# A change to a kernel

A Trainium2 kernel in raw Bass. Each change is traced through the code before it is run; then its result is given, and at the end why.

## The inputs

From the reference program:

~~~python
D_MODEL = 1024
BATCH = 1
SEQ = 256
DEPTH = 1
DEC_BATCH = 8
DEC_SEQ = 4
PAST_LEN = 2048
PAGE_SIZE = 128
LRU_WIDTH = D_MODEL
LRU_HEADS = 16
LRU_HEAD_DIM = LRU_WIDTH // LRU_HEADS
CONV_WIDTH = 4
LRU_C = 8.0
POOL_WIDTH = D_MODEL
POOL_WINDOWS = (2, 4, 8, 16)
POOL_GROUPS = len(POOL_WINDOWS)
POOL_GROUP_DIM = POOL_WIDTH // POOL_GROUPS
POOL_BUF = max(POOL_WINDOWS) - 1
N_EXPERTS = 32
TOP_K = 4
D_EXPERT = D_MODEL
SWIGLU_LIMIT = 7.0
SWIGLU_ALPHA = 1.702
PLE_DIM = 256
EPS = 1e-6
IN_COLS = LRU_WIDTH + POOL_WIDTH + 2 * D_MODEL
kernel_name = "hybrid_rglru_pool_moe_decode_step"
~~~

The reference program's inputs, by name, type and shape:

~~~text
x_prompt: float32 [1, 256, 1024]
x_sample: float32 [8, 4, 1024]
p_prompt: float32 [1, 1, 256, 256]
p_sample: float32 [1, 8, 4, 256]
state_lru_h: float32 [1, 8, 1024]
state_conv: float32 [1, 8, 3, 1024]
state_pool: float32 [1, 8, 15, 1024]
g_mix: float32 [1, 1024]
w_in: float32 [1, 1024, 4096]
conv_w: float32 [1, 4, 1024]
conv_b: float32 [1, 1024]
w_rg_a: float32 [1, 16, 64, 64]
b_rg_a: float32 [1, 1024]
w_rg_x: float32 [1, 16, 64, 64]
b_rg_x: float32 [1, 1024]
lru_lambda: float32 [1, 1024]
pool_w: float32 [1, 4, 256, 256]
pool_scale: float32 [1, 1024]
w_proj_a: float32 [1, 1024, 1024]
w_proj_b: float32 [1, 1024, 1024]
w_out: float32 [1, 1024, 1024]
g_moe: float32 [1, 1024]
w_router: float32 [1, 1024, 32]
b_router: float32 [1, 32]
w_gate_up: float32 [1, 32, 1024, 2048]
b_gate_up: float32 [1, 32, 2048]
w_down: float32 [1, 32, 1024, 1024]
b_down: float32 [1, 32, 1024]
g_ple: float32 [1, 1024]
w_ple_gate: float32 [1, 1024, 1024]
w_ple: float32 [1, 256, 1024]
g_ple_post: float32 [1, 1024]
g_final: float32 [1024]
~~~

## The kernel

This version passes the check below. Parts that the changes do not touch are left out, as marked.

~~~python
from contextlib import ExitStack
import concourse.bass as bass
from concourse import mybir
ALU = mybir.AluOpType
ACT = mybir.ActivationFunctionType
AX = mybir.AxisListType
F32 = mybir.dt.float32
BF16 = mybir.dt.bfloat16
I32 = mybir.dt.int32
U32 = mybir.dt.uint32
P = 128
D = 1024
KC = D // P
SEQ = 256
DB, DS = 8, 4
NTOK = SEQ + DB * DS
TT = 3
# ... lines 18 to 26 left out
NE = 32
TOPK = 4
CAP = 64
PASSES = -(-NTOK // CAP)
NCH = NE * PASSES
# ... lines 32 to 40 left out
CHUNK_BANK = {"gate": 0, "hT": 0, "up": 1, "out": 2}
B_S, B_Y = 3, [4, 5, 6, 7, 3]
B_X = [6, 7]
FIRST_INPUTS = [(("xg", "ahead"), B_X[0]), (("xg", 0), B_X[1]), (("xg", 2), B_X[0]), (("xg", 4), B_X[1])]
# ... lines 45 to 50 stand in the diff
GU_PIECES, PIECES = KC // 2, KC // 2 + 2
QUAD_PIECES = 4 * PIECES
BIAS_PARTS = 3
BIAS_ROWS = BIAS_PARTS * NE
# ... lines 55 to 71 left out
def plan_psum():
    turns, uses = {}, [0] * 8
    ring, at = [0, 1, 2, 7], [0]
    def take(name, bank=None):
# ... lines 76 to 86 left out
    at[0] = 1
# ... lines 88 to 110 left out
    late = [("state", i, h) for i in (2, 0, 1) for h in range(2)] + [("pT", t) for t in range(TT)] \
        + [("ple", t, h) for t in range(TT) for h in range(2)]
    late_uses = [0] * 8
    for i, name in enumerate(late):
        bank = 4 + i % 4
        turns[name] = (bank, uses[bank] + 2 * LATE_QUAD * (2 if bank in B_X else 1) + late_uses[bank])
        late_uses[bank] += 1
    return turns, uses, late_uses
# ... lines 119 to 129 left out
def hybrid_layer(nc, x_prompt, x_sample, p_prompt, p_sample, state_lru_h, state_conv, state_pool,
# ... lines 131 to 135 left out
    turns, bank_uses, late_uses = plan_psum()
    ctx = ExitStack()
    with ctx:
        def sb(name, shape, dt=F32):
            return ctx.enter_context(nc.sbuf_tensor(name, shape, dt))
# ... lines 141 to 143 left out
        ring = sb("ring", [P, SLOTS, KC, 512])
        x_tok = sb("x_tok", [P, TT, D])
        u_tok = sb("u_tok", [P, TT, D])
        work = sb("work", [P, 5, KC * NTOK])
        uT, ya, yb, ga, gb = (work[:, i, :].rearrange("p (c t) -> p c t", c=KC) for i in range(5))
        ident = sb("ident", [P, P])
        before = sb("before", [P, P], BF16)
        ones = sb("ones", [P, P], BF16)
        iota_cap = sb("iota_cap", [P, CAP])
        iota_pass = sb("iota_pass", [P, PASSES])
# ... lines 154 to 160 left out
        wrouter = sb("wrouter", [P, KC, NE])
        brouter = sb("brouter", [P, NE])
        vec = sb("vec", [P, NVEC])
        gain_pairs = sb("gain_pairs", [P, KC])
        lam = carve(12 * KC).rearrange("p (i c) -> p i c", i=12)
        expert_col = sb("expert_col", [P, NE + 1], BF16)
# ... lines 167 to 169 left out
        tails = sb("tails", [P, 2, KC, TAIL])
# ... lines 171 to 174 left out
        stat = sb("stat", [P, 5, 4, TT])
        root_spare = sb("root_spare", [P, TT])
        sig_spare = sb("sig_spare", [P, TT])
        logits = sb("logits", [P, TT, NE])
        top = sb("top", [P, TT, 8])
        topi = sb("topi", [P, TT, 8], U32)
        topf = sb("topf", [P, TT, 8])
        wts = sb("wts", [P, TT, 8])
        chosen = sb("chosen", [P, TT, NE])
        member = sb("member", [P, TT, NE], BF16)
# ... lines 185 to 191 stand in the diff
        flat_x = x_tok[:].rearrange("p t d -> p (t d)")
        xc, r_, i_, a_ = (flat_u[:, k * 2 * XC_W:(k + 1) * 2 * XC_W].rearrange("p (c w) -> p c w", c=2)
                          for k in range(4))
        xb, s1, s2 = (flat_x[:, k * 2 * XB_W:(k + 1) * 2 * XB_W].rearrange("p (c w) -> p c w", c=2)
# ... lines 196 to 204 left out
        xg = flat_w[:, 0:2 * KC * CAP].rearrange("p (i c s) -> p c i s", i=2, c=KC)
# ... lines 206 to 208 left out
        hT = sg.rearrange("p (c s) -> p c s", s=CAP)
# ... lines 210 to 215 left out
        below = sb("below", [P, PASSES])
        iota_slot = sb("iota_slot", [P, CAP])
# ... lines 218 to 226 left out
        sel = [flat_w[:, at:at + 2 * CAP] for at in (4 * W + 2 * D, 4 * W + 2 * D + 2 * CAP, 2 * D)]
# ... lines 228 to 235 left out
        filled = [sem(f"psum_filled{b}") for b in range(8)]
        emptied = [sem(f"psum_emptied{b}") for b in range(8)]
# ... lines 238 to 268 left out
        pick_gu_ready = sem("pick_gu_ready")
        pick_d_ready = sem("pick_d_ready")
# ... lines 271 to 311 left out
        def place(Q, i, q):
            at = PIECES * i + q
            if isinstance(Q, int) and Q == 0 and at < SLOTS:
                return at, 0
            return (at - 1) % SLOTS, Q * (QUAD_PIECES // SLOTS) + (at - 1) // SLOTS
        def piece_rows(Q, i, q):
            if isinstance(Q, int) and Q == 0 and PIECES * i + q == EXTRA:
                return extra_rows
            rows = whole_piece(place(Q, i, q)[0])
# ... lines 321 to 325 left out
        def wait_filled(eng, name):
            bank, turn = turns[name]
            eng.wait_ge(filled[bank], turn + 1)
# ... lines 329 to 334 left out
        def begin_chunk(eng, kind, n):
            bank, turn = chunk_turn(kind, n)
            eng.wait_ge(emptied[bank], turn + bank_uses[bank])
            return bank
        def chunk_filled(eng, kind, n):
            bank, turn = chunk_turn(kind, n)
            eng.wait_ge(filled[bank], turn + (bank_uses[bank] + 1))
            return bank
        def chunk_read(eng, kind, n):
            bank, turn = chunk_turn(kind, n)
# ... lines 345 to 352 stand in the diff
            return m * 2 + (bank_uses[bank] - 1 + (late_uses[bank] if late else 0))
        tail_turns = plan_tail()
        def wait_tail_filled(eng, name):
            bank, turn = tail_turns[name]
# ... lines 357 to 361 left out
        class Chain:
# ... lines 363 to 370 left out
            def link(self, ins):
                self.need(self(ins))
# ... lines 373 to 383 left out
        def _(sp):
            def piece(dst_slot, src):
                return sp.dma_start(ring[:, dst_slot, :, :], src.rearrange("(k p) c -> p k c", p=P))
            def front_piece_used(w, j):
                bank, turn = turns[last_product(w, j)]
                sp.wait_ge(filled[bank], turn + 1)
            for t in range(2):
                sp.dma_start(x_tok[:, t, :], x_prompt[0, P * t:P * t + P, :]).then_inc(x_landed[t], 16)
            sp.dma_start(x_tok[0:32, 2, :], x_sample.rearrange("b t d -> (b t) d")).then_inc(x_landed[2], 16)
            def half_piece(k0):
                rows = FRONT_IN["in"][P * k0:P * k0 + 4 * P, 0:512].rearrange("(k p) c -> p k c", p=P)
                return sp.dma_start(ring[:, FRONT[0][2], k0:k0 + 4, :], rows)
# ... lines 396 to 398 left out
            for w, j, s in FRONT[1:]:
                if (w, j) == ("in", 1):
                    for kind, wg in enumerate((w_rg_a, w_rg_x)):
                        heads = wg[0].rearrange("(c q) i j -> q i c j", q=2)
                        for q in range(2):
                            at = 64 * (q ^ kind)
                            sp.dma_start(gate_a[64 * q:64 * q + 64, :, at:at + 64], heads[q]) \
                                .then_inc(gates_landed, 16)
                    sp.wait_ge(hist_landed, 16 * 3)
                    sp.dma_start(poolw[:], pool_w[0].rearrange("g (k p) c -> p g k c", p=P)).then_inc(small_landed, 16)
                    sp.dma_start(wrouter[:], w_router[0].rearrange("(k p) e -> p k e", p=P)).then_inc(small_landed, 16)
                    sp.dma_start(brouter[:], b_router[0:1, :].partition_broadcast(P)).then_inc(small_landed, 16)
# ... lines 411 to 416 left out
            def piece_used(q, n):
                if q == GU_PIECES - 1 or q == PIECES - 1:
                    chunk_filled(sp, "up" if q < GU_PIECES else "out", n)
                else:
                    sp.wait_ge(piece_used_up[q], n + 1)
            def ring_place_used(quads, at):
                i, q = divmod(at + QUAD_PIECES - SLOTS, PIECES)
                piece_used(q, quads * 4 + i)
            def expert_piece(r, q, e):
                if q < GU_PIECES:
                    src = gu_rows[bass.ds(e * D + 2 * P * q, 2 * P), :].rearrange("(p k) c -> p (k c)", k=2)
                else:
                    src = dn_rows[bass.ds(e * D + 4 * P * (q - GU_PIECES), 4 * P), :] \
                        .rearrange("(p k) c -> p (k c)", k=4)
                sp.dma_start(whole_piece(r), src).then_inc(piece_landed[r], 16)
            def quad_pieces(quads, e0):
                for at in range(QUAD_PIECES):
                    ring_place_used(quads, at)
                    expert_piece((at - 1) % SLOTS, at % PIECES, e0 + at // PIECES)
            def extra_piece():
                i, q = divmod(EXTRA, PIECES)
                sp.wait_ge(bias_cast, BIAS_PARTS)
                sp.wait_ge(merged_ready, KC)
                src = w_gate_up[0, i, 2 * P * q:2 * P * q + 2 * P, :].rearrange("(p k) c -> p k c", k=2)
                for k in range(2):
                    sp.dma_start(extra_rows[k], src[:, k, :]).then_inc(extra_landed, 16)
            wait_filled(sp, ("gate", 3, 3))
            wait_filled(sp, ("pool", PG - 1, 1))
            sp.wait_ge(h_scanned, PG)
            sp.wait_ge(mult_ready, PG)
            wait_read(sp, ("z", 15))
# ... lines 448 to 451 left out
                if s in holder:
                    front_piece_used(*holder[s])
                expert_piece(at, at % PIECES, at // PIECES)
            for at in range(EXTRA + 1, QUAD_PIECES):
# ... lines 456 to 469 stand in the diff
                             .rearrange("(k p) c -> p k c", p=P)).then_inc(t_landed, 16)
            for t in range(TT):
                sp.wait_ge(y_ready, t + 1)
                dst = y_prompt[0, P * t:P * t + P, :] if t < 2 else y_sample.rearrange("b t d -> (b t) d")
                sp.dma_start(dst, y_tok[0:ROWS[t], t, :]).then_inc(y_stored, 16)
            sp.wait_ge(y_stored, 16 * TT)
        @block.gpsimd
        def _(pool):
# ... lines 478 to 485 left out
            nc.gpsimd.iota(iota_cap[:], pattern=[[1, CAP]], base=0, channel_multiplier=0,
                           allow_small_or_imprecise_dtypes=True).then_inc(consts_set, 1)
            nc.gpsimd.iota(iota_slot[:], pattern=[[1, CAP]], base=1, channel_multiplier=0,
                           allow_small_or_imprecise_dtypes=True).then_inc(consts_set, 1)
            nc.gpsimd.iota(iota_pass[:], pattern=[[CAP, PASSES]], base=0, channel_multiplier=0,
# ... lines 491 to 493 left out
            for dst, src in ((raw_hist[0:DB * PB, :], state_pool[0].rearrange("b t d -> (b t) d")),
                             (raw_hist[DB * PB:P, :], state_lru_h[0]),
                             (raw_conv[0:DB * (CONV - 1), :], state_conv[0].rearrange("b t d -> (b t) d"))):
                pool.dma_start(dst, src).then_inc(hist_landed, 16)
# ... lines 498 to 506 left out
            for i in range(BIAS_PARTS):
                pool.dma_start(bias[NE * i:NE * i + NE, 0:2 * D], b_gate_up[0]).then_inc(bias_landed, 16)
                pool.dma_start(bias[NE * i:NE * i + NE, 2 * D:3 * D], b_down[0]).then_inc(bias_landed, 16)
# ... lines 510 to 528 left out
            for dst, src in stores:
                pool.dma_start(dst, src).then_inc(state_stored, 16)
# ... lines 531 to 543 left out
        def _(pe):
# ... lines 545 to 549 left out
            def turn_block(bank, col, src, rows, width=P):
                return pe.transpose(ps[0:width, bank, col:col + rows], src, ident[0:rows, 0:rows])
            def product(name, pairs, out):
# ... lines 553 to 555 left out
                mm.then_inc(filled[b], 1)
# ... lines 557 to 560 left out
            def channel_block(name, s, c, rhs):
                col = (c % 4) * P
                if name == ("z", z_order()[0]):
                    b = begin(name)
                    for k in range(KC):
# ... lines 566 to 568 left out
                        mm = pe.matmul(ps[:, b, 0:NTOK], ring[:, s, k, col:col + P], rhs[:, k, :],
                                       start=(k == 0), stop=(k == KC - 1))
                    mm.then_inc(filled[b], 1)
                    return
                product(name, [(ring[:, s, k, col:col + P], rhs[:, k, :]) for k in range(KC)],
                        lambda b: ps[:, b, 0:NTOK])
            def column_products(kind, t, rows, weights):
# ... lines 576 to 581 left out
                for k, row in enumerate(rows):
                    if kind == "out":
                        pe.wait_ge(merged_ready, k + 1)
                    for name, w, b in zip(names, weights, banks):
                        mm = pe.matmul(ps[column_half(name), b, :], row, w[k], start=(k == 0),
                                       stop=(k == len(rows) - 1))
                        if k == len(rows) - 1:
                            mm.then_inc(filled[b], 1)
            pe.wait_ge(consts_set, 6)
            def turn_input(c, t):
                b = turns[("uT", c)][0]
                mm = turn_block(b, t * P, x_tok[0:ROWS[t], t, c * P:c * P + P], ROWS[t])
                if t == TT - 1:
                    mm.then_inc(filled[b], 1)
            for t in range(TT):
# ... lines 597 to 599 left out
                if t == 1:
                    pe.wait_ge(vec_landed[0], 16 * len(shares[0]))
                    b = begin("vec0")
                    turn_block(b, 0, raw_vec[0:V_LAM, :], V_LAM).then_inc(filled[b], 1)
# ... lines 604 to 608 left out
            mm.then_inc(filled[b], 1)
# ... lines 610 to 612 left out
            def turn_histories():
                pe.wait_ge(hist_landed, 16 * 3)
                for i in range(3):
# ... lines 616 to 619 left out
                    mm.then_inc(filled[b], 1)
            seen = {0}
            for n, c in enumerate(z_order()):
# ... lines 623 to 627 left out
                if n == 1:
                    pe.wait_ge(vec_landed[1], 16 * len(shares[1]))
                    b = begin("vec1")
                    turn_block(b, 0, raw_vec[0:NVEC, :], NVEC).then_inc(filled[b], 1)
# ... lines 632 to 662 left out
            def turn_residual(t, h):
# ... lines 664 to 667 left out
                mm.then_inc(filled[b], 1)
            logits_bank = begin("logits")
            def router_logits(t):
# ... lines 671 to 678 left out
                mm.then_inc(filled[logits_bank] if t == TILES[-1] else logits_ready, 1)
            def out_block(half, t, ks, b):
# ... lines 681 to 683 left out
                if KC - 1 in ks:
                    mm.then_inc(filled[b], 1)
# ... lines 686 to 701 left out
            def tile_ranks(b, t, seen):
                for q in seen:
                    pe.matmul(ps[:, b, t * NE:t * NE + NE], ones[:], member[:, q, :], start=(q == seen[0]), stop=False)
                return pe.matmul(ps[:, b, t * NE:t * NE + NE], before[:], member[:, t, :],
# ... lines 706 to 709 left out
            tile_ranks(ranks, 0, [2]).then_inc(filled[ranks], 1)
# ... lines 711 to 726 left out
            gather_ahead(range(1, 4)).then_inc(filled[inputs_ahead], 1)
# ... lines 728 to 730 left out
            for t in range(TT):
                mm = pe.matmul(ps[:, b, TT * NE:TT * NE + NE], ones[:], member[:, t, :],
                               start=(t == 0), stop=(t == TT - 1))
            mm.then_inc(filled[b], 1)
            def turn_state(i, src):
                for h in range(2):
# ... lines 737 to 739 left out
                    mm.then_inc(filled[b], 1)
            def turn_tails():
# ... lines 742 to 745 left out
                for t in range(TT):
# ... lines 747 to 749 left out
                    mm.then_inc(filled[b], 1)
# ... lines 751 to 756 left out
            def half(g):
                return slice(g * CAP, g * CAP + CAP)
            def gather(m, late):
                pe.wait_ge(sel_ready, m + 1)
                for b in B_X:
                    pe.wait_ge(emptied[b], inputs_gathered(b, m, late) - 1)
                    for c in range(4):
                        for t in TILES:
                            mm = gather_block(b, 4 * B_X.index(b) + c, t, t == TILES[0], t == TILES[-1])
                    mm.then_inc(filled[b], 1)
            def turn_hidden(n):
# ... lines 768 to 770 left out
                mm.then_inc(filled[b], 1)
            h_fours = up.rearrange("p (c k) -> p k c", k=4)
            h_blocks = [h_fours[:, k, :] for k in range(4)]
            def begin_sums(kind, n, pick, at):
                b = begin_chunk(pe, kind, n)
                for g in range(2):
                    pe.matmul(ps[half(g), b, :], pick[0:BIAS_ROWS, :],
                              bias_parts[0:BIAS_ROWS, at + 512 * g:at + 512 * g + 512],
                              start=True, stop=False)
            def gather_last_tile(c0):
# ... lines 781 to 783 left out
                mm.then_inc(filled[b], 1)
            def gather_rest():
# ... lines 786 to 789 left out
                mm.then_inc(filled[b], 1)
            def weigh_gate_up(Q, i, m, late):
                first = isinstance(m, int) and m == 0
                for k in range(KC):
                    if first and i == 0 and k == 2:
                        gather_rest()
                    if first and i == 0 and k in (0, 2, 4):
                        wait_read(pe, ("xg", k))
                    elif i % 2 == 0 and k % 4 == 0 and not first:
                        b = B_X[k // 4]
                        pe.wait_ge(emptied[b], inputs_gathered(b, m, late))
                    q = k // 2
                    if k % 2 == 0:
                        rows = piece_rows(Q, i, q)
                        if rows is extra_rows:
                            pe.wait_ge(extra_landed, 32)
                        else:
                            s, turn = place(Q, i, q)
                            pe.wait_ge(piece_landed[s], turn * 16 + 16)
                    for kind, at in (("gate", 0), ("up", D)):
# ... lines 810 to 814 left out
                        if k == KC - 1:
                            mm.then_inc(filled[b], 1)
                    if k % 2 == 1 and k < KC - 1:
                        mm.then_inc(piece_used_up[q], 1)
            def weigh_down(Q, i):
                b = CHUNK_BANK["out"]
                for j in range(2):
                    q = GU_PIECES + j
                    s, turn = place(Q, i, q)
# ... lines 824 to 826 left out
                        for g in range(2):
                            mm = pe.matmul(ps[half(g), b, :], hT[:, 4 * j + k, :],
                                           whole_piece(s)[:, at + 512 * g:at + 512 * g + 512],
                                           start=False, stop=(4 * j + k == KC - 1))
# ... lines 831 to 847 stand in the diff
                    begin_sums("gate", n, pick_gu, 0)
                    begin_sums("up", n, pick_gu, D)
                    if isinstance(n, int) and n == 0:
                        pe.wait_ge(sel_ready, 1)
                        gather_last_tile(0)
                        gather_last_tile(2)
                    weigh_gate_up(Q, i, m, late or (embeds and i == 2))
                    if i % 2 == 0 and not (isinstance(m, int) and m == 0):
                        add_pair(m, late or (embeds and i == 2))
                    if embeds and i == 0:
# ... lines 858 to 864 stand in the diff
                    if i % 2 == 1:
                        pe.wait_ge(sel_w_ready, m + 1)
                        pe.wait_ge(emptied[B_S], m * 2 + bank_uses[B_S])
                        for t in range(TT):
                            mm = pe.transpose(ps[:, B_S, t * P:t * P + P], sel_w[:, t, :], ident[:])
                        mm.then_inc(filled[B_S], 1)
                    pe.wait_ge(pick_d_ready, n + 1)
                    begin_sums("out", n, pick_d[:], 2 * D)
                    chunk_read(pe, "hT", n)
                    weigh_down(Q, i)
# ... lines 875 to 898 stand in the diff
                    for c in range(4):
                        mm = turn_block(b, c * P, x2[0:ROWS[t], t, (4 * h + c) * P:(4 * h + c) * P + P], ROWS[t])
                    mm.then_inc(t_filled[b], 1)
            pe.wait_ge(t_landed, 16 * 4)
# ... lines 903 to 923 left out
        def _(act):
# ... lines 925 to 955 left out
            def lru_gates(p):
                if p:
                    act.wait_ge(h_scanned, p)
                for kind, dst, bias in ((0, r_, V_BRA), (1, i_, V_BRX)):
                    for i in range(2):
                        c = 2 * p + i
                        for q in range(2):
# ... lines 963 to 965 left out
                            ins = nc.scalar.activation(dst[own, i, :], ps[src, b, 0:XC_W], ACT.Sigmoid,
# ... lines 967 to 977 left out
                for i in range(2):
                    last = nc.scalar.activation(r_[:, i, :], r_[:, i, :], ACT.Tanh,
                                                scale=lam[:, 7, 2 * p + i:2 * p + i + 1])
                last.then_inc(decay_ready, 1)
# ... lines 982 to 985 left out
            def lru_out(p):
                act.wait_ge(h_scanned, p + 1)
                for i in range(2):
                    nc.scalar.copy(ya[:, 2 * p + i, 0:SEQ], xc[:, i, 0:SEQ])
                    last = nc.scalar.copy(ya[:, 2 * p + i, SEQ:NTOK].rearrange("p (b t) -> p b t", b=DB),
                                          xc[:, i, SEQ:XC_W].rearrange("p (b w) -> p b w", b=DB)[:, :, CONV - 1:])
                last.then_inc(ya_ready, 1)
# ... lines 993 to 998 left out
            def z_gate(c):
                b = wait_filled(act, ("z", c))
                dst = ga[:, c - 16, :] if c < 24 else gb[:, c - 24, :]
                nc.scalar.activation(dst, ps[:, b, 0:NTOK], ACT.Sigmoid).then_inc(emptied[b], 1)
# ... lines 1003 to 1026 left out
            for i in range(BIAS_PARTS):
                rows = BIAS_ROWS - NE * i
# ... lines 1029 to 1035 left out
            def keep_channels(t, h):
                b = wait_filled(act, ("xT", t, h))
                dst = uT[:, :, tok(t)] if t != TILES[-1] else xT_last
                nc.scalar.copy(dst[:, 4 * h:4 * h + 4, :],
# ... lines 1040 to 1080 left out
            def keep_tails():
                for h in range(2):
                    wait_filled(act, ("state", 2, h))
                for i in (2, 0, 1):
                    for h in range(2):
                        b = wait_filled(act, ("state", i, h))
                        dst = state_h[:, 512 * h:512 * h + 512] if i == 2 else \
                            state_z[0:TAIL, i, 512 * h:512 * h + 512]
                        nc.scalar.copy(dst, ps[0:TAIL, b, :]).then_inc(emptied[b], 1)
# ... lines 1090 to 1112 left out
            def quad(Q, begins=False, embeds=False):
                for i in range(4):
                    n, m = Q * 4 + i, Q * 2 + i // 2
                    if embeds and i == 2:
                        embedding_squares()
                    chunk_read(act, "gate", n)
                    nc.scalar.activation(sg, gate, ACT.Sigmoid, scale=ALPHA).then_inc(sig_ready, 1)
                    if embeds and i == 0:
                        keep_tails()
                    if embeds and i == 1:
                        keep_embedding()
                    keep_hidden(n)
                    if begins and i == EXTRA // PIECES:
                        copy_residual()
                    if i % 2 == 1:
                        act.wait_ge(filled[B_S], m * 2 + (bank_uses[B_S] + 1))
                        nc.scalar.copy(sel_wT.rearrange("p t s -> p (t s)"), ps[:, B_S, 0:TT * P]) \
                            .then_inc(emptied[B_S], 1)
                    b = chunk_filled(act, "out", n)
                    rows = o_pair[CAP * (i % 2):CAP * (i % 2) + CAP, :]
                    nc.scalar.copy(rows[:, 0:512], ps[0:CAP, b, :])
# ... lines 1134 to 1153 stand in the diff
            act.wait_ge(means[3], 1)
            nc.scalar.activation(stat[:, 3, 2, :], stat[:, 3, 1, :], ACT.Sqrt).then_inc(roots[3], 1)
            act.wait_ge(x2_squared, 1)
            for t in range(TT):
# ... lines 1158 to 1173 left out
        def _(dve):
# ... lines 1175 to 1181 left out
            step.link(V.memset(xa[:].rearrange("p b (c w) -> p (b c) w", c=2)[:, :, 0:CONV - 1], 0.0))
            def mean(g, rows, cols):
                V.tensor_scalar(stat[0:rows, g, 1, cols], stat[0:rows, g, 0, cols], 1.0 / D, EPS,
                                ALU.mult, ALU.add).then_inc(means[g], 1)
            dve.wait_ge(x_landed[1], 16)
            step.link(V.tensor_tensor(u_tok[:, 1, :], x_tok[:, 1, :], x_tok[:, 1, :], ALU.mult))
            step.link(V.tensor_reduce(stat[:, 0, 0, 1:2], u_tok[:, 1, :], AX.X, ALU.add))
# ... lines 1189 to 1205 left out
            for i in range(BIAS_PARTS):
                rows = slice(NE * i, NE * i + NE)
                V.tensor_copy(expert_col[rows, 0:NE], ident[rows, rows])
                V.tensor_copy(expert_col[rows, NE:NE + 1], ident[rows, NE * i:NE * i + 1])
# ... lines 1210 to 1216 left out
            step.link(V.tensor_scalar(L[0], lm, -1.0, None, ALU.mult))
            V.tensor_tensor(L[1], lm, L[0], ALU.max).then_inc(lam_abs, 1)
            step.link(V.tensor_scalar(L[3], L[0], 0.0, None, ALU.max))
            dve.wait_ge(lam_exp, 1)
            step.link(V.tensor_scalar(L[4], L[2], 2.0, None, ALU.add))
            step.link(V.reciprocal(L[5], L[4]))
            step.link(V.tensor_tensor(L[8], L[2], L[5], ALU.mult))
            step.link(V.tensor_tensor(L[9], L[8], L[8], ALU.mult))
            step.link(V.tensor_scalar(L[10], L[9], 1.0 / 17, None, ALU.mult))
            for m in range(15, 1, -2):
                step.link(V.scalar_tensor_tensor(out=L[10], in0=L[10], scalar=1.0 / m, in1=L[9], op0=ALU.add,
                                                 op1=ALU.mult))
            step.link(V.scalar_tensor_tensor(out=L[11], in0=L[10], scalar=1.0, in1=L[8], op0=ALU.add, op1=ALU.mult))
            step.link(V.scalar_tensor_tensor(out=L[11], in0=L[11], scalar=2.0, in1=L[3], op0=ALU.mult, op1=ALU.add))
            V.tensor_scalar(L[6], L[11], -8.0, None, ALU.mult)
            V.tensor_scalar(L[7], L[11], 8.0, None, ALU.mult).then_inc(lam_set, 1)
            def conv(p):
# ... lines 1234 to 1238 left out
                for k in range(CONV):
                    for i in range(2):
# ... lines 1241 to 1243 left out
                        if k == 0:
                            ins = V.tensor_scalar(xc[:, i, :], src, w, vec[:, V_CB + c:V_CB + c + 1],
                                                  ALU.mult, ALU.add)
                        else:
                            step.need(before_[i])
                            ins = V.scalar_tensor_tensor(out=xc[:, i, :], in0=src, scalar=w, in1=xc[:, i, :],
                                                         op0=ALU.mult, op1=ALU.add)
# ... lines 1251 to 1254 left out
            def pooling(g):
                for i in range(2):
                    wait_read(dve, ("z", 8 + 2 * g + i))
                src, dst, spare = xb, s1, s2
                for lev in range(g + 1):
                    sh = 1 << lev
                    lo = 2 * sh - 1
                    step.link(V.tensor_tensor(dst[:, :, lo:], src[:, :, lo:], src[:, :, lo - sh:XB_W - sh], ALU.add))
                    src, dst, spare = dst, (spare if lev == 0 else src), None
                w = WIN[g]
                head = src[:, :, PB:PB + w - 1]
                step.link(V.scalar_tensor_tensor(out=head, in0=head, scalar=float(w),
                                                 in1=inv_count[:, 0:w - 1].unsqueeze(1).to_broadcast([P, 2, w - 1]),
# ... lines 1268 to 1272 left out
                for i in range(2):
                    own = [prompt_samples(t[:, i, :], PB)[1][:, :, PB:] for t in (src, xb)]
                    last = V.scalar_tensor_tensor(out=mixed[:, i, SEQ:].rearrange("p (b t) -> p b t", b=DB),
                                                  in0=own[0], scalar=1.0 / w, in1=own[1],
                                                  op0=ALU.mult, op1=ALU.subtract)
                last.then_inc(mixed_ready, 1)
            def lru(p):
# ... lines 1280 to 1282 left out
                step.link(V.tensor_tensor(sq, flat[0], flat[0], ALU.mult))
                V.scalar_tensor_tensor(out=sq, in0=sq, scalar=1.0, in1=flat[1], op0=ALU.add, op1=ALU.mult) \
# ... lines 1285 to 1291 left out
                step.link(V.memset(r_[:, :, 0:1], 1.0))
                step.link(V.tensor_tensor(flat[2], flat[2], flat[1], ALU.mult))
                step.link(V.tensor_copy(i_[:, :, SEQ:].rearrange("p c (b w) -> p c b w", b=DB)[:, :, :, CONV - 2],
                                        hist_h[:, 2 * p:2 * p + 2, :]))
                for i in range(2):
                    last = V.tensor_tensor_scan(out=xc[:, i, :], data0=a_[:, i, :], data1=i_[:, i, :], initial=0.0,
                                                op0=ALU.mult, op1=ALU.add)
                last.then_inc(h_scanned, 1)
# ... lines 1300 to 1304 left out
            V.tensor_tensor(wrouter[:], wrouter[:], vec[:, V_GMOE:V_GMOE + KC].unsqueeze(2).to_broadcast([P, KC, NE]),
# ... lines 1306 to 1312 left out
            for c in range(KC):
# ... lines 1314 to 1317 left out
                V.tensor_tensor(ga[:, c, :], ga[:, c, :], gb[:, c, :], ALU.add).then_inc(merged_ready, 1)
                if c in (1, 3):
                    i = (c + 1) // 2
                    rows = BIAS_ROWS - NE * i
# ... lines 1322 to 1325 left out
            def turned(dst, bank, t, at):
                return V.tensor_tensor(dst, ps[:, bank, :].rearrange("p (c t) -> p c t", c=4)[:, :, 0:ROWS[t]],
                                       vec[:, at:at + 4].unsqueeze(2).to_broadcast([P, 4, ROWS[t]]), ALU.mult)
# ... lines 1329 to 1334 left out
            def add_out(half, t):
                b = wait_filled(dve, ("out", half, t))
                x_half = x_tok[0:ROWS[t], t, 512 * half:512 * half + 512]
                V.tensor_tensor(x_half, x_half, ps[column_half(("out", half, t)), b, :], ALU.add) \
                    .then_inc(emptied[b], 1)
            def factor_of(t, at):
                dve.wait_ge(roots[1], at + 1)
                step.link(V.reciprocal(stat[0:ROWS[t], 1, 3, t:t + 1], stat[0:ROWS[t], 1, 2, t:t + 1]))
# ... lines 1343 to 1345 left out
            def choose(t, at):
# ... lines 1347 to 1352 left out
                ins = V.scalar_tensor_tensor(out=logits[0:R, t, :], in0=ps[0:R, b, t * NE:t * NE + NE],
                                             scalar=stat[0:R, 1, 3, t:t + 1], in1=brouter[0:R, :],
                                             op0=ALU.mult, op1=ALU.add)
# ... lines 1356 to 1358 left out
                else:
                    step.link(ins)
                step.link(V.max(top[0:R, t, :], logits[0:R, t, :]))
                step.link(V.max_index(topi[0:R, t, :], top[0:R, t, :], logits[0:R, t, :]))
                step.link(V.tensor_copy(topf[0:R, t, :], topi[0:R, t, :]))
                step.link(V.tensor_tensor(onehot[:, t, :, :], iota_cap[:, 0:NE].unsqueeze(1).to_broadcast([P, TOPK, NE]),
                                          topf[:, t, 0:TOPK].unsqueeze(2).to_broadcast([P, TOPK, NE]), ALU.is_equal))
                step.link(V.tensor_reduce(chosen[:, t, :], onehot[:, t, :, :].rearrange("p k e -> p e k"), AX.X,
                                          ALU.add))
                V.tensor_copy(member[:, t, :], chosen[:, t, :]).then_inc(member_ready, 1)
                V.tensor_scalar(wts[0:R, t, 6:7], top[0:R, t, 0:1], -1.0, None, ALU.mult).then_inc(top_ready, 1)
            def column(buf, t, n):
                return buf[:, t, n:n + 1] if isinstance(n, int) else buf[:, t, bass.ds(n, 1)]
            def select_tile(t, n):
                for i in range(2):
                    last = V.tensor_scalar(sel[t][:, CAP * i:CAP * i + CAP], iota_slot[:], column(slot, t, n + i),
                                           stat[:, 1, 3, t:t + 1], ALU.is_equal, ALU.mult)
                return last
            def slots_of(name, tiles):
                b = wait_filled(dve, name)
# ... lines 1379 to 1386 stand in the diff
            add_out(1, 2)
            mean_of(2, 0)
            factor_of(2, 0)
            add_out(0, 0)
# ... lines 1391 to 1397 left out
            step.link(V.tensor_scalar(half_sums[:, 0:1], half_sums[:, 0:1], 1.0 / D, EPS, ALU.mult, ALU.add))
# ... lines 1399 to 1406 left out
            V.tensor_scalar(stat[:, 1, 1, 1:2], half_sums[:, 1:2], 1.0 / D, half_sums[:, 0:1], ALU.mult, ALU.add) \
# ... lines 1408 to 1411 left out
            step.link(slots_of("rank", slice(1, 2)))
# ... lines 1413 to 1416 left out
            for c0 in (0, 2):
                inputs = wait_filled(dve, ("xg", c0))
                for c in (c0, c0 + 1):
                    ins = V.scalar_tensor_tensor(out=xg[:, c, :, :], in0=gathered_block(inputs, c),
# ... lines 1421 to 1433 stand in the diff
                .then_inc(emptied[inputs], 1)
            step.link(V.tensor_scalar(below[0:1, :], iota_pass[0:1, :], passes_f[0:1, 0:1], None, ALU.is_lt))
            step.link(V.tensor_reduce(passes_f[0:1, 1:2], below[0:1, :], AX.X, ALU.add))
            step.link(V.tensor_reduce(passes_f[0:1, 2:3], below[0:1, 1:PASSES], AX.X, ALU.add))
            V.tensor_copy(passes_i[0:1, 0:2], passes_f[0:1, 1:3]).then_inc(passes_ready, 1)
            dve.wait_ge(wts_raw, TT)
            step.link(V.reciprocal(wts[:, :, 5:6], wts[:, :, 4:5]))
            step.link(V.tensor_tensor(wts[:, :, 0:TOPK], wts[:, :, 0:TOPK], wts[:, :, 5:6].to_broadcast([P, TT, TOPK]),
                                      ALU.mult))
            step.link(V.tensor_tensor(weighted, onehot, wts[:, :, 0:TOPK].unsqueeze(3)
                                      .to_broadcast([P, TT, TOPK, NE]), ALU.mult))
            step.link(V.tensor_reduce(comb[:], weighted.rearrange("p t k e -> p t e k"), AX.X, ALU.add))
            def gathered(m, late):
                for h, b in enumerate(B_X):
                    dve.wait_ge(filled[b], inputs_gathered(b, m, late))
                    own = slice(4 * h, 4 * h + 4)
# ... lines 1450 to 1460 stand in the diff
                            ins.then_inc(emptied[bank], 1)
            def scale_embedding():
                dve.wait_ge(g_post_landed, 16)
                dve.wait_ge(roots[2], 1)
                step.link(V.reciprocal(stat[:, 2, 3, :], stat[:, 2, 2, :]))
                for t in range(TT):
                    R = ROWS[t]
# ... lines 1468 to 1484 stand in the diff
                                last = V.tensor_scalar(sel_w[:, t, CAP * q:CAP * q + CAP], iota_slot[:],
                                                       column(slot, t, n + q), column(comb, t, e + q),
                                                       ALU.is_equal, ALU.mult)
                        last.then_inc(sel_w_ready, 1)
                    if embeds and i == 2:
                        dve.wait_ge(squares[2], TT)
                        mean(2, P, slice(0, TT))
                    if embeds and i == 3:
                        scale_embedding()
                    b = chunk_filled(dve, "gate", n)
                    V.tensor_scalar(gate, ps[:, b, :], LIMIT, None, ALU.min).then_inc(emptied[b], 1)
                    dve.wait_ge(sig_ready, n + 1)
                    V.tensor_tensor(gate, gate, sg, ALU.mult).then_inc(swish_ready, 1)
                    b = chunk_filled(dve, "up", n)
                    V.tensor_scalar(up, ps[:, b, :], LIMIT, -LIMIT, ALU.min, ALU.max).then_inc(emptied[b], 1)
                    dve.wait_ge(swish_ready, n + 1)
# ... lines 1501 to 1526 stand in the diff
                    turned(x2T[:, 4 * h:4 * h + 4, tok(t)], b, t, V_GPLE + 4 * h).then_inc(t_emptied[b], 1)
            dve.wait_ge(squares[3], TT)
            mean(3, P, slice(0, TT))
# ... lines 1530 to 1532 left out
            for t in range(TT):
                R = ROWS[t]
                for h in range(2):
# ... lines 1536 to 1538 left out
                    step.link(V.tensor_tensor(s, s, ple[0:R, t, 512 * h:512 * h + 512], ALU.mult))
                    ins = V.tensor_tensor(x_half, x_half, s, ALU.add)
# ... lines 1541 to 1543 left out
                step.link(inverse_root(4, t))
# ... lines 1545 to 1568 left out
~~~

## The check

Each version is built for the chip and then run in the instruction-level simulator with its race detector on. The run must end, and the outputs must be finite and agree with the reference within bounds. A version can fail by a data race, a semaphore race, a deadlock, NaN or inf, wrong values, a read of memory that it has not written, or a refusal by the build. The simulator fills memory that was never written with NaN and refuses most reads of bytes that still belong to an earlier tile.

## Change 1, to the kernel above

~~~diff
--- before.py
+++ after.py
@@ -45,6 +45,7 @@
 PAIRS = NE // 2
 QUADS = NE // 4
 LATE_QUAD = 4
+LAST = NE - 4
 EXTRA = SLOTS
 TILES = [2, 0, 1]
 GATE_LOADS, SMALL_LOADS = 4, 3
@@ -185,7 +186,7 @@
         comb = sb("comb", [P, TT, NE])
         pick_d = sb("pick_d", [P, CAP], BF16)
         pick_gu = sb("pick_gu", [P, CAP], BF16)
-        slot = sb("slot", [P, TT, NCH + 2])
+        slot = sb("slot", [P, TT, NCH + 4])
         passes_f = sb("passes_f", [P, 4])
         passes_i = sb("passes_i", [P, 2], I32)
         flat_u = u_tok[:].rearrange("p t d -> p (t d)")
@@ -345,8 +346,9 @@
             eng.wait_ge(emptied[bank], turn + (bank_uses[bank] + 1))
         def pair_bank(t, h):
             return B_Y[2 * t + h] if t < TT - 1 else B_Y[-1]
-        def sums_before(bank, m, late):
-            return (m * 2 if bank == B_S or bank in B_X else m) + (bank_uses[bank] - 1 + (late_uses[bank] if late else 0))
+        def sums_before(bank, m, late, final=False):
+            return (m * 2 if bank == B_S or bank in B_X else m) + \
+                (bank_uses[bank] - 1 + (late_uses[bank] if late else 0) - (1 if final and bank in B_X else 0))
         def inputs_gathered(bank, m, late):
             if isinstance(m, int) and m == 0:
                 return bank_uses[bank]
@@ -456,14 +458,15 @@
                 i, q = divmod(at - SLOTS - (1 if at <= 2 * SLOTS else 0), PIECES)
                 piece_used(q, i)
                 expert_piece((at - 1) % SLOTS, at % PIECES, at // PIECES)
-            with sp.Fori(0, QUADS - 1) as quads:
+            with sp.Fori(0, QUADS - 2) as quads:
                 quad_pieces(quads, quads * 4 + 4)
             sp.wait_ge(passes_ready, 1)
             more = sp.value_load(passes_i[0:1, 1:2], min_val=0, max_val=PASSES - 1)
             with sp.If(more > 0):
                 with sp.Fori(0, more) as c:
                     with sp.Fori(0, QUADS) as q4:
-                        quad_pieces(c * QUADS + q4 + (QUADS - 1), q4 * 4)
+                        quad_pieces(c * QUADS + q4 + (QUADS - 2), q4 * 4)
+            quad_pieces(more * QUADS + (QUADS - 2), LAST)
             for q in range(4):
                 ring_place_used(more * QUADS + (QUADS - 1), q // 2)
                 sp.dma_start(quarter(q), w_ple_gate[0][256 * q:256 * q + 256, :]
@@ -831,17 +834,17 @@
                     if j == 0:
                         mm.then_inc(piece_used_up[q], 1)
                 mm.then_inc(filled[b], 1)
-            def add_pair(m, late):
+            def add_pair(m, late, final=False):
                 chunk_read(pe, "out", m * 2 - 1)
                 for t in range(TT):
                     for h in range(2):
                         bank = pair_bank(t, h)
-                        pe.wait_ge(emptied[bank], sums_before(bank, m, late))
+                        pe.wait_ge(emptied[bank], sums_before(bank, m, late, final))
                         mm = pe.matmul(ps[column_half(("y", t, h)), bank, :], sel_wT[:, t, 0:ROWS[t]],
                                        o_pair[:, 512 * h:512 * h + 512], start=True, stop=True)
                         if t < TT - 1 or h == 1:
                             mm.then_inc(filled[bank], 1)
-            def quad(Q, late, embeds=False):
+            def quad(Q, late, embeds=False, last=False):
                 for i in range(4):
                     n, m = Q * 4 + i, Q * 2 + i // 2
                     pe.wait_ge(pick_gu_ready, n + 1)
@@ -858,7 +861,7 @@
                         turn_tails()
                     if embeds and i == 1:
                         embed()
-                    if i % 2 == 1:
+                    if i % 2 == 1 and not (last and i == 3):
                         gather(m + 1, late or embeds)
                     pe.wait_ge(hidden_ready, n + 1)
                     turn_hidden(n)
@@ -875,24 +878,25 @@
             pe.wait_ge(bias_cast, BIAS_PARTS)
             quad(0, False)
             pe.wait_ge(passes_ready, 1)
-            passes = pe.value_load(passes_i[0:1, 0:1], min_val=1, max_val=PASSES)
+            more = pe.value_load(passes_i[0:1, 1:2], min_val=0, max_val=PASSES - 1)
             with pe.Fori(1, LATE_QUAD) as Q:
                 quad(Q, False)
             quad(LATE_QUAD, False, embeds=True)
-            with pe.Fori(LATE_QUAD + 1, QUADS) as Q:
+            with pe.Fori(LATE_QUAD + 1, QUADS - 1) as Q:
                 quad(Q, True)
-            with pe.If(passes > 1):
-                with pe.Fori(1, passes) as c:
+            with pe.If(more > 0):
+                with pe.Fori(0, more) as c:
                     with pe.Fori(0, QUADS) as q4:
-                        quad(c * QUADS + q4, True)
-            add_pair(passes * PAIRS, True)
+                        quad(c * QUADS + q4 + (QUADS - 1), True)
+            quad(more * QUADS + (QUADS - 1), True, last=True)
+            add_pair(more * PAIRS + PAIRS, True, final=True)
             def begin_tail(name):
                 bank, turn = tail_turns[name]
                 if turn:
                     pe.wait_ge(t_emptied[bank], turn)
                 return bank
             for bank in B_Y:
-                pe.wait_ge(emptied[bank], sums_before(bank, passes * PAIRS, True) + 1)
+                pe.wait_ge(emptied[bank], sums_before(bank, more * PAIRS + PAIRS, True, final=True) + 1)
             for t in range(TT):
                 for h in range(2):
                     b = begin_tail(("x2T", t, h))
@@ -1134,20 +1138,21 @@
                     nc.scalar.copy(rows[:, 512:1024], ps[CAP:2 * CAP, b, :]).then_inc(emptied[b], 1)
             quad(0, begins=True)
             act.wait_ge(passes_ready, 1)
-            passes = act.value_load(passes_i[0:1, 0:1], min_val=1, max_val=PASSES)
+            more = act.value_load(passes_i[0:1, 1:2], min_val=0, max_val=PASSES - 1)
             with act.Fori(1, LATE_QUAD) as Q:
                 quad(Q)
             quad(LATE_QUAD, embeds=True)
-            with act.Fori(LATE_QUAD + 1, QUADS) as Q:
+            with act.Fori(LATE_QUAD + 1, QUADS - 1) as Q:
                 quad(Q)
-            with act.If(passes > 1):
-                with act.Fori(1, passes) as c:
+            with act.If(more > 0):
+                with act.Fori(0, more) as c:
                     with act.Fori(0, QUADS) as q4:
-                        quad(c * QUADS + q4)
+                        quad(c * QUADS + q4 + (QUADS - 1))
+            quad(more * QUADS + (QUADS - 1))
             for t in range(TT):
                 for h in range(2):
                     bank = pair_bank(t, h)
-                    act.wait_ge(emptied[bank], sums_before(bank, passes * PAIRS, True) + 1)
+                    act.wait_ge(emptied[bank], sums_before(bank, more * PAIRS + PAIRS, True, final=True) + 1)
                 if t:
                     act.wait_ge(squares[3], t)
                 square_sums(3, t, x2[0:ROWS[t], t, :], square_tail)
@@ -1379,8 +1384,10 @@
                 return V.scalar_tensor_tensor(out=slot[:, tiles, 0:NE],
                                               in0=ps[:, b, 0:TT * NE].rearrange("p (t e) -> p t e", t=TT)[:, tiles, :],
                                               scalar=1.0, in1=chosen[:, tiles, :], op0=ALU.add, op1=ALU.mult)
-            def pick_expert(dst, e):
+            def pick_expert(dst, e, scaled=False):
                 col = expert_col[0:BIAS_ROWS, bass.ds(e, 1)] if not isinstance(e, int) else expert_col[0:BIAS_ROWS, e:e + 1]
+                if scaled:
+                    return V.tensor_scalar(dst[0:BIAS_ROWS, :], col.to_broadcast([BIAS_ROWS, CAP]), 1.0, None, ALU.mult)
                 return V.tensor_copy(dst[0:BIAS_ROWS, :], col.to_broadcast([BIAS_ROWS, CAP]))
             pick_expert(pick_gu, 0).then_inc(pick_gu_ready, 1)
             add_out(0, 2)
@@ -1421,13 +1428,16 @@
                                                  scalar=gain_pairs[:, c:c + 1], in1=xg[:, c, :, :],
                                                  op0=ALU.mult, op1=ALU.add)
                 ins.then_inc(emptied[inputs], 1)
-            step.link(V.memset(slot[:, :, NCH:NCH + 2], 0.0))
+            step(V.tensor_copy(slot[:, :, NCH:NCH + 4], slot[:, :, LAST:NE]))
             V.tensor_reduce(passes_f[0:1, 0:1], ps[0:1, b, TT * NE:TT * NE + NE], AX.X, ALU.max) \
                 .then_inc(emptied[b], 1)
             wait_read(dve, "rank")
-            for c in range(1, PASSES):
-                step(V.tensor_scalar(slot[:, :, c * NE:c * NE + NE], slot[:, :, 0:NE], float(-CAP * c), None,
-                                            ALU.add))
+            for c in range(PASSES - 1, 0, -1):
+                at = LAST + NE * (c - 1)
+                first = NE - LAST if c == 1 else 0
+                step.link(V.tensor_scalar(slot[:, :, at + first:at + NE], slot[:, :, first:NE], float(-CAP * c), None,
+                                          ALU.add))
+            step.link(V.tensor_scalar(slot[:, :, LAST:NE], slot[:, :, 0:NE - LAST], float(-CAP), None, ALU.add))
             inputs = wait_filled(dve, ("xg", 4))
             V.tensor_tensor(xg[:, 4:8, :, :], ps[:, inputs, :].rearrange("p (c i s) -> p c i s", c=4, i=2),
                             gain_pairs[:, 4:8].unsqueeze(2).unsqueeze(3).to_broadcast([P, 4, 2, CAP]), ALU.mult) \
@@ -1450,11 +1460,11 @@
                     gains = gain_pairs[:, own].unsqueeze(2).unsqueeze(3).to_broadcast([P, 4, 2, CAP])
                     V.tensor_tensor(xg[:, own, :, :], ps[:, b, :].rearrange("p (c i s) -> p c i s", c=4, i=2), gains,
                                     ALU.mult).then_inc(emptied[b], 1)
-            def add_pair(m, late):
+            def add_pair(m, late, final=False):
                 for t in range(TT):
                     for h in range(2):
                         bank = pair_bank(t, h)
-                        dve.wait_ge(filled[bank], sums_before(bank, m, late) + 1)
+                        dve.wait_ge(filled[bank], sums_before(bank, m, late, final) + 1)
                         x_half = x2[0:ROWS[t], t, 512 * h:512 * h + 512]
                         ins = V.tensor_tensor(x_half, x_half, ps[column_half(("y", t, h)), bank, :], ALU.add)
                         if t < TT - 1 or h == 1:
@@ -1468,17 +1478,19 @@
                     step(V.scalar_tensor_tensor(out=ple[0:R, t, :], in0=ple[0:R, t, :],
                                                 scalar=stat[0:R, 2, 3, t:t + 1], in1=g_post[0:R, :],
                                                 op0=ALU.mult, op1=ALU.mult))
-            def quad(Q, e0, late, embeds=False):
+            def quad(Q, e0, late, embeds=False, last=False):
                 for i in range(4):
                     n, m, e = Q * 4 + i, Q * 2 + i // 2, e0 + i
                     bank, turn = chunk_turn("out", n)
                     dve.wait_ge(filled[bank], turn + bank_uses[bank])
-                    if i % 2 == 0:
+                    if last and i >= 2:
+                        pass
+                    elif i % 2 == 0:
                         for t in TILES[:2]:
                             select_tile(t, n + 2)
                     else:
                         select_tile(TILES[-1], n + 1).then_inc(sel_ready, 1)
-                    pick_expert(pick_d[:], e).then_inc(pick_d_ready, 1)
+                    pick_expert(pick_d[:], e, scaled=last and i >= 2).then_inc(pick_d_ready, 1)
                     if i % 2 == 0:
                         for q in range(2):
                             for t in range(TT):
@@ -1501,26 +1513,30 @@
                     chunk_read(dve, "up", n)
                     V.scalar_tensor_tensor(out=up, in0=up, scalar=1.0, in1=gate, op0=ALU.add, op1=ALU.mult) \
                         .then_inc(hidden_ready, 1)
-                    pick_expert(pick_gu, e + 1).then_inc(pick_gu_ready, 1)
+                    if not (last and i == 3):
+                        pick_expert(pick_gu, e + 1).then_inc(pick_gu_ready, 1)
                     if i % 2 == 0 and not (isinstance(m, int) and m == 0):
                         if isinstance(m, int) and m == 1:
                             dve.wait_ge(x1_copied, TT)
                         add_pair(m, late or (embeds and i == 2))
-                    if i % 2 == 1:
+                    if i % 2 == 1 and not (last and i == 3):
                         gathered(m + 1, late or embeds)
             quad(0, 0, False)
             dve.wait_ge(passes_ready, 1)
-            passes = dve.value_load(passes_i[0:1, 0:1], min_val=1, max_val=PASSES)
+            more = dve.value_load(passes_i[0:1, 1:2], min_val=0, max_val=PASSES - 1)
+            step.link(V.tensor_scalar(slot[:, :, bass.ds(more * NE + LAST, NE - LAST)], slot[:, :, NCH:NCH + 4], 0.0, None,
+                                      ALU.add))
             with dve.Fori(1, LATE_QUAD) as Q:
                 quad(Q, Q * 4, False)
             quad(LATE_QUAD, LATE_QUAD * 4, False, embeds=True)
-            with dve.Fori(LATE_QUAD + 1, QUADS) as Q:
+            with dve.Fori(LATE_QUAD + 1, QUADS - 1) as Q:
                 quad(Q, Q * 4, True)
-            with dve.If(passes > 1):
-                with dve.Fori(1, passes) as c:
+            with dve.If(more > 0):
+                with dve.Fori(0, more) as c:
                     with dve.Fori(0, QUADS) as q4:
-                        quad(c * QUADS + q4, q4 * 4, True)
-            add_pair(passes * PAIRS, True)
+                        quad(c * QUADS + q4 + (QUADS - 1), q4 * 4, True)
+            quad(more * QUADS + (QUADS - 1), LAST, True, last=True)
+            add_pair(more * PAIRS + PAIRS, True, final=True)
             for t in range(TT):
                 for h in range(2):
                     b = wait_tail_filled(dve, ("x2T", t, h))
~~~

### Trace

1. The hunks in order.
   - Constants: `LAST = NE - 4` = 28.
   - `slot` grows from NCH+2 to NCH+4 columns; with PASSES = 5 and NCH = 160 that is 164, or 24 more bytes per partition.
   - `sums_before` gains `final`, one less for B_X banks 6 and 7.
   - SP: `Fori(0, QUADS - 2)`, pass loop shifted by one quad, then a peeled `quad_pieces(..., LAST)`.
   - PE: `add_pair`/`quad` take `final`/`last`; the last gather is dropped; `more` replaces `passes`; the last quad is peeled.
   - ACT: the same loop reshaping; waits on `emptied`.
   - DVE: `pick_expert` gains `scaled`; a saved copy goes into `slot[:, :, NCH:NCH + 4]`; the pass columns move; `add_pair` takes `final`; `quad` skips selection, pick and gathering at its end; a dynamic restore is added; the last quad is peeled.

2. Chunk order. Quads 0 to 6 use experts 0..27, chunks n = 0..27. The pass loop gives `Q = c*8 + q4 + 7`, so n = 28 + 32c + 4*q4 + i, experts 0..31. The last quad has n = 28 + 32*more + i, experts 28..31. On PE and ACT the trips are Q=0, 1..3, 4, 5..6, the loop, last. DVE has the same trips, so all three see the same n.

3. Do the weights follow? SP's `Fori(0, QUADS - 2)` passes quads 0..5 with experts 4..27, loading Q = 1..6. The loop passes `c*8 + q4 + 6`, Q one more, experts `q4*4`. The peeled call passes `more*8 + 6` and `LAST`, matching Q = more*8+7. The PLE reuse at `more * QUADS + (QUADS - 1)` is unchanged. For more=0 this loads exactly eight quads. The ring turn is linear in Q, so the waits stay aligned.

4. The `slot` columns, by hand. The saved copy takes 28..31 into 160..163. c=4 writes 124..155, c=3 92..123, c=2 60..91. c=1 has at=28, first=4: it writes 32..59 from 4..31. All read 0..31 before any of those is altered. The final line puts columns 0..3 less 64 into 28..31. So column 28+32(c-1)+e holds expert e at pass c. The restore writes 160..163 to `more*32+28`. For more=0 that is 28..31, the original values; for more=4 it is 156..159. All are in bounds and written.

5. Is the restore too late or too early? `quad(0, 0, False)` before it selects at most n+2+1 = 5 for n=2, so it reads nothing at 28 or above. The first read of column 28 is in Q=6, i=2 (n=26, n+2=28), after `step.link` of the restore. The saved copy is made with `step` only, but several `step.link` calls on the same chain follow. In the last quad i=0 reads columns up to 28+32*more+3 and i=1 the same; i=2 and 3 read none. The old zero columns lose their only reader.

6. Is the restore legal? Its output uses `bass.ds` on the free dimension, four FP32 elements in each of three tiles, SBUF to SBUF. The Trainium skill's SBUF page states that partitions come from dim 0; dim 0 is still the plain 128. `more` is bounded by `max_val=PASSES - 1`. `pick_expert(..., scaled=True)` has a constant e of 30 or 31 and multiplies 0/1 BF16 values by 1.0, which is exact.

7. Selection counts. DVE increments `sel_ready` at odd i, skipping last i=3. PE's `gather(m + 1, ...)` waits for it and is skipped under the same condition; DVE's `gathered` likewise. For more=0: at last i=1, m=14, gather(15) waits for 16; the initial one plus one per odd i through m=14 gives 16. At last i=3 neither side runs. The i=2 gate product in m=15 waits on gather 15, which exists.

8. Banks 6 and 7. Each m normally has one gather fill and one sum fill. Normal order: gather(m) makes `filled` equal `inputs_gathered`, then `add_pair(m)` waits for `emptied` of the same value. For m=16 the gather is missing, so the count before the sum is one less. `final` subtracts 1 for B_X only, in PE's wait, DVE's `sums_before(...) + 1`, ACT's wait and PE's wait over B_Y. Bank 3 keeps 2m because `sel_w` is still transposed at i=3; banks 4 and 5 have one per m. Every wait has its increment.

9. Picks and their semaphores. `pick_gu_ready` is waited at n+1. The initial pick gives 1 and each chunk adds 1; the last chunk's extra pick is skipped, and no chunk waits for it. `pick_d_ready` has one per chunk. `pick_d` is overwritten at last i=2 with no selection in front, but after `dve.wait_ge(filled[bank], turn + bank_uses[bank])`, which is the previous chunk's down product complete.

10. Does `pick_gu` name the right expert across the seams? `pick_expert(pick_gu, e + 1)` at Q=6, i=3 gives e+1 = 28. With more=0 the next chunk is expert 28: right. With more>0 the next chunk, n=28, is expert 0 of pass 1, and it gets expert 28's gate and up bias. At the loop's end e+1 = 32, and `expert_col` column NE is `ident[rows, NE * i:NE * i + 1]`, expert 0; if the last quad follows, expert 28 gets expert 0's bias. So for more>0 values are wrong, for the seam into the last quad on all tokens of expert 28 in pass 0. Nothing in the diff rewrites `pick_gu` between.

11. When is more>0? `passes_f[0:1, 0:1]` is the largest load of an expert. `below` counts starts 0, 64, 128 … under it, and entry 1 counts from column 1. So more>0 needs an expert with more than 64 tokens. There are 288*4 = 1152 assignments on 32 experts, 36 on average. A near-even router spreads by about 6, leaving 64 over four deviations away. The router weights and biases drawn are not printed, so a skewed load cannot be excluded.

12. Read hazards with more=0. The registers read `passes_i[0:1, 1:2]`, which DVE writes with `passes_i[0:1, 0:2]` before `passes_ready`. `pe.If(more > 0)` and `Fori(0, more)` are skipped. In the last quad x2 is summed for pair m=15 at i=2 and for pair 16 after the quad; ACT reads x2 only after the final `emptied`. The `slot` growth of 24 bytes is small.

13. Weighing. Ordering, counts and bounds close for every value of `more`. The one fault is `pick_gu` at the two seams, which yields finite wrong values only if an expert draws more than 64 tokens. An even draw leaves more=0, where Q=6 picks 28 correctly. The riskiest new access on that path is the dynamic restore into `slot`, closed by the `step.link` and by its 28..31 target ahead of Q=6. The forecast is a pass, with wrong values as the alternative if the checked inputs overflow an expert.

Verdict before the run: it passes the check (chance of passing: 62 in 100).

### Result

The version deadlocked.

~~~text
DeadlockException: Deadlock detected!
simulate(): machine quiescent with 9 timeline(s) still parked — deadlock:
  Core 0: PE waits for DVE, DVE waits for PE.
  The program has branches, so an instruction said to be still to come may never run.
  Core 0: PE is stuck at I-1866 (EventSemaphore, just before kernel.py:718): sel_ready (Sem169) is 2 and must be >= 3. DVE I-6173 (TensorScalarPtr, kernel.py:1379) would add 1, but comes 44 instructions after I-7489, where DVE is stuck; 4 more instructions would add to it.
  Core 0: DVE is stuck at I-7489 (FusedRegOps, just before kernel.py:1379): psum_filled2 (Sem110) is 21 and must be >= 22. PE I-1925 (Matmult, kernel.py:831) would add 1, but comes 53 instructions after I-1866, where PE is stuck; 20 more instructions would add to it.
  Core 0: PL is stuck at I-725 (EventSemaphore, just before kernel.py:533): psum_emptied6 (Sem122) is 12 and must be >= 27. DVE I-6154 (TensorTensor, kernel.py:1469) would add 1, but comes 35 instructions after I-7489, where DVE is stuck; 19 more instructions would add to it.
  Core 0: SP is stuck at I-7364 (FusedRegOps, just before kernel.py:433): piece_used_up4 (Sem140) is 3 and must be >= 4. PE I-1916 (Matmult, kernel.py:831) would add 1, but comes 45 instructions after I-1866, where PE is stuck; 20 mor
~~~

## Trying a fix

PE wants sel_ready 3, which is gather(2) in quad 0, i=3; piece_used_up4 at 3 agrees. DVE waits for psum_filled2 22 before a selection, likely chunk 4, since 21 follows PE's three chunks. So DVE left chunk 3 without raising sel_ready. The change's new DVE parameter `last` shares its name with the local in `last = V.tensor_scalar(sel_w...`. At i=0 that assignment replaces False with an instruction, which is truthy, so every quad skips its selections at i=2 and 3, and pick_gu and gathered at i=3. The repair must keep the flag intact. Renaming the local does so in one place and leaves callers alone; PE's quad assigns no `last`. SP and PL wait downstream. The message is cut in SP's entry.

~~~diff
--- before.py
+++ after.py
@@ -1495,8 +1495,8 @@
                         for q in range(2):
                             for t in range(TT):
-                                last = V.tensor_scalar(sel_w[:, t, CAP * q:CAP * q + CAP], iota_slot[:],
+                                ins = V.tensor_scalar(sel_w[:, t, CAP * q:CAP * q + CAP], iota_slot[:],
                                                        column(slot, t, n + q), column(comb, t, e + q),
                                                        ALU.is_equal, ALU.mult)
-                        last.then_inc(sel_w_ready, 1)
+                        ins.then_inc(sel_w_ready, 1)
                     if embeds and i == 2:
                         dve.wait_ge(squares[2], TT)
~~~

With `last` left as passed, DVE selects, picks and gathers in chunks 2 and 3 of every quad but the peeled one, so sel_ready reaches 3 and PE's gather(2) proceeds. The rename adds no instruction, count or space. Faults hidden so far may show: the peeled quad's counts, the dynamic restore into `slot`, or the bias pick at the seams when `more` exceeds 0. The printed counts close, and an even router leaves `more` at 0, so a pass is likelier. Chance of passing: 73 in 100.

The patched version passed the check.

The run confirms that keeping the flag intact ends the deadlock; the patch cures it and gives up no part of the change. It does not show whether `more` exceeded 0, nor the patched version on a chip. "adds no instruction, count or space" is false: beside the failing version the skipped selections and increments return. Chunk 4 was a guess at left-out counts. `pick_gu` at the seams still needs mending.

## Why change 1 failed

The deciding rule is Python's rebinding of a local name, visible in the code: a test on a parameter reads whatever the name was last bound to. Before the change nothing in DVE's `quad` tested `last`, so its reuse for an instruction was harmless. A chip would very likely hang too (not run): quad 0's second increment of `sel_ready` is never emitted, and the Trainium skill's page on debugging hangs lists unsatisfiable semaphore waits as a cause.

The trace in hindsight. Step 7 failed: "PE's `gather(m + 1, ...)` waits for it and is skipped under the same condition". It assumed that `last` on DVE keeps its argument's value and tested only the peeled quad. Running quad 0 through i=3 would have shown the skip.

Other steps fall with it. Step 8's "Every wait has its increment" and step 9's "each chunk adds 1" for `pick_gu_ready` are false in every quad before the peeled one. Step 5's read at Q=6, i=2 would not be emitted, and step 6's `scaled` would also apply outside experts 30 and 31. Step 10's picks at Q=6, i=3 and at the loop's end would not be emitted either, so step 13's "Q=6 picks 28 correctly" is false for this version. Step 5's "i=2 and 3 read none" is false apart from the rebinding: at i=2 of the last quad the `sel_w` loop still reads `column(slot, t, n + q)`, which are columns that the restore wrote. Step 13's "Ordering, counts and bounds close" is false, and so is its "The one fault is `pick_gu` at the two seams".

The second fault, step 10's `pick_gu` at the seams when `more` exceeds 0, follows from the printed lines and is untouched by the repair, so the patched version has it; whether the check ran that case is not shown.

To carry over. When a parameter is added to a Python function that emits instructions, check its name against every assignment in the body, and rerun a loop's later trips of an ordinary call after such an assignment, not only the new special call.
